# A change to a kernel

A Trainium2 kernel in raw Bass for eight cores. Each change is traced through the code before it is run; then its result is given, and at the end why.

## The inputs

From the reference program:

~~~python
D_MODEL = 2048
BATCH = 2
SEQ = 4096
DEPTH = 2
DEC_BATCH = 16
DEC_SEQ = 16
PAST_LEN = 2048
CHUNK = 64
N_MIXERS = 2
N_CONV_LAYERS = (DEPTH + 1) // 2
N_ATTN_LAYERS = DEPTH // 2
CONV_WIDTH = 31
CONV_STATE = CONV_WIDTH - 1
HEAD_DIM = 64
N_HEADS = D_MODEL // HEAD_DIM
N_KV_HEADS = N_HEADS // 8
GROUP = N_HEADS // N_KV_HEADS
QKV_DIM = (N_HEADS + 2 * N_KV_HEADS) * HEAD_DIM
WINDOW = 128
WIN_CHUNKS = WINDOW // CHUNK
BAND = WINDOW + CHUNK
N_BUCKETS = 32
MAX_DISTANCE = 128
D_FF = -(-8 * D_MODEL // (3 * 256)) * 256
EPS = 1e-6
kernel_name = "streaming_conformer_swa_sink_hybrid_step"
def setup_inputs(seed: int = 0) -> dict:
    key = jax.random.key(seed)
    ks = jax.random.split(key, 32)
    def nrm(k, shape, scale):
        return jax.random.normal(k, shape, jnp.float32) * scale
    D = D_MODEL
    return {
        "x_prompt": nrm(ks[0], (BATCH, SEQ, D), 1.0),
        "x_sample": nrm(ks[1], (DEC_BATCH, DEC_SEQ, D), 1.0),
        "c_prompt": nrm(ks[2], (BATCH, D), 1.0),
        "c_sample": nrm(ks[3], (DEC_BATCH, D), 1.0),
        "state_conv": nrm(ks[4], (N_CONV_LAYERS, DEC_BATCH, CONV_STATE, D), 0.5),
        "cache_win_k": nrm(ks[5], (N_ATTN_LAYERS, DEC_BATCH, WINDOW, N_KV_HEADS, HEAD_DIM), 1.0),
        "cache_win_v": nrm(ks[6], (N_ATTN_LAYERS, DEC_BATCH, WINDOW, N_KV_HEADS, HEAD_DIM), 1.0),
        "w_mod": nrm(ks[7], (DEPTH, D, 6 * D), 0.5 * D ** -0.5),
        "b_mod": nrm(ks[8], (DEPTH, 6 * D), 0.02),
        "norm_mix": 1.0 + nrm(ks[9], (DEPTH, D), 0.02),
        "norm_ffn": 1.0 + nrm(ks[10], (DEPTH, D), 0.02),
        "w_pw1": nrm(ks[11], (N_CONV_LAYERS, D, 2 * D), D ** -0.5),
        "b_pw1": nrm(ks[12], (N_CONV_LAYERS, 2 * D), 0.02),
        "w_dw": nrm(ks[13], (N_CONV_LAYERS, CONV_WIDTH, D), CONV_WIDTH ** -0.5),
        "b_dw": nrm(ks[14], (N_CONV_LAYERS, D), 0.02),
        "conv_ln_g": 1.0 + nrm(ks[15], (N_CONV_LAYERS, D), 0.02),
        "conv_ln_b": nrm(ks[16], (N_CONV_LAYERS, D), 0.02),
        "w_pw2": nrm(ks[17], (N_CONV_LAYERS, D, D), D ** -0.5),
        "b_pw2": nrm(ks[18], (N_CONV_LAYERS, D), 0.02),
        "w_qkv": nrm(ks[19], (N_ATTN_LAYERS, D, QKV_DIM), D ** -0.5),
        "b_qkv": nrm(ks[20], (N_ATTN_LAYERS, QKV_DIM), 0.02),
        "w_o": nrm(ks[21], (N_ATTN_LAYERS, N_HEADS * HEAD_DIM, D), (N_HEADS * HEAD_DIM) ** -0.5),
        "b_o": nrm(ks[22], (N_ATTN_LAYERS, D), 0.02),
        "attn_sinks": nrm(ks[23], (N_ATTN_LAYERS, N_HEADS), 1.0),
        "rel_bias_table": nrm(ks[24], (N_HEADS, N_BUCKETS), 0.5),
        "w_gu": nrm(ks[25], (DEPTH, D, 2 * D_FF), D ** -0.5),
        "w_down": nrm(ks[26], (DEPTH, D_FF, D), D_FF ** -0.5),
        "norm_out": 1.0 + nrm(ks[27], (D,), 0.02),
    }
~~~

## The kernel

This version passes the check below. Parts that the changes do not touch are left out, as marked.

~~~python
import numpy as np
import itertools
from collections import deque
import concourse.bass as bass
import concourse.mybir as mybir
from concourse.bass_utils import run_bass_kernel_spmd
from contextlib import ExitStack
F32 = mybir.dt.float32
BF16 = mybir.dt.bfloat16
U8 = mybir.dt.uint8
AF = mybir.ActivationFunctionType
ALU = mybir.AluOpType
D = 2048
KC = 16
DFF = 5632
NFF = 44
SEQ = 4096
NCORES = 8
EPS = 1e-6
NX = 1184
NH = 1216
NU = 1280
NHALF = 9
NQ = 1056
NKT = 1440
GRP = 8
SIZES = [8, 8, 8, 8, 4, 8]
FIRST = [0, 8, 16, 24, 32, 36]
VO = {}
# ... lines 30 to 32 left out
    VO[_n] = _o
    _o += _c
NVEC = _o
def t5_bucket_np(rel):
    nb = 16
    max_exact = 8
    ret = np.where(rel > 0, nb, 0)
    n = np.abs(rel)
    nf = np.maximum(n, 1).astype(np.float32)
    large = max_exact + (np.log(nf / max_exact) / np.float32(np.log(128 / max_exact)) * (nb - max_exact)).astype(np.int32)
    large = np.minimum(large, nb - 1)
    return ret + np.where(n < max_exact, n, large)
class Eng:
    def __init__(self, nc, eng, name, es):
        self.e = eng
        self.sem = es.enter_context(nc.semaphore(name))
        self.n = 0
        self.last = None
        self.marked = True
        self.seen = {}
    def emit(self, inst):
        self.last = inst
        self.marked = False
        return inst
    def tick(self):
        if not self.marked:
            self.n += 1
            self.last.then_inc(self.sem, 1)
            self.marked = True
        return (self.sem, self.n)
    def wait(self, *ts):
        for t in ts:
            if t is None:
                continue
            sem, v = t
            if v <= 0:
                continue
            k = id(sem)
            if self.seen.get(k, 0) >= v:
                continue
            self.e.wait_ge(sem, v)
            self.seen[k] = v
def build_nc():
    nc = bass.Bass("TRN2", target_bir_lowering=False, dynamic_dma_scratch_size=8192)
    dt_in = lambda n, s: nc.dram_tensor(n, list(s), F32, kind="ExternalInput").ap()
    dt_out = lambda n, s: nc.dram_tensor(n, list(s), F32, kind="ExternalOutput").ap()
# ... lines 79 to 106 left out
    tsc = nc.dram_tensor("tsc", [32, 16 * 257], F32)
    es = ExitStack()
    with es:
        sb = lambda n, s, d: es.enter_context(nc.sbuf_tensor(n, list(s), d))
        X = sb("X", (128, KC, NX), F32)
        HBraw = sb("HBraw", (128, KC * NH * 2), U8)
        UBraw = sb("UBraw", (128, KC * NX * 2), U8)
        RING = sb("RING", (128, NHALF * 2048), BF16)
        SCR = sb("SCR", (128, 23808), U8)
        VTs = sb("VTs", (128, NVEC), F32)
        MOD = sb("MOD", (128, 2, 96, 3), F32)
        AM = sb("AM", (128, KC, 3), F32)
        G1B = sb("G1B", (128, KC, 3), F32)
        M4 = sb("M4", (128, 32), BF16)
        ONESF = sb("ONESF", (128, 128), F32)
        ONESB = sb("ONESB", (128, 128), BF16)
        FLAG = sb("FLAG", (128, 1), F32)
        SCT = sb("SCT", (128, KC, 3), BF16)
        EPSC = sb("EPSC", (128, 1), F32)
        IDB = sb("IDB", (128, 128), BF16)
        NSK = sb("NSK", (128, 20), F32)
        MASKV = sb("MASKV", (128, 1), F32)
        NM = sb("NM", (128, 3, 4), F32)
        DEN = sb("DEN", (128, 3, 4), F32)
        RD = sb("RD", (128, 3, 4), F32)
        PB1 = sb("PB1", (128, 4, 192), BF16)
        BQ8 = sb("BQ8", (128, 16), F32)
        PSALL = es.enter_context(nc.psum_tensor("ps", [128, 4096], F32))
        PS = [PSALL[:, 512 * i:512 * i + 512] for i in range(8)]
        def carve(raw, off, shape, dtype):
            n = int(np.prod(shape[1:]))
            bs = 2 if dtype == BF16 else 4
            v = raw[:, off:off + n * bs].bitcast(dtype)
            if len(shape) == 3:
                v = v.rearrange("p (a b) -> p a b", b=shape[2])
            elif len(shape) == 4:
                v = v.rearrange("p (a b c) -> p a b c", b=shape[2], c=shape[3])
            return v
        HB = carve(HBraw, 0, (128, KC, NH), BF16)
        U = carve(UBraw, 0, (128, 2, NU), BF16)
        U4 = carve(UBraw, 5120, (128, 2, 4, NU), BF16)
        STB = carve(UBraw, 25600, (128, KC, 60), BF16)
        ZS = carve(UBraw, 0, (128, KC, NX), BF16)
        QT = carve(UBraw, 0, (128, 8, 2 * NQ), BF16)
        QTC = QT[:, :, 0:2048].rearrange("p n (c a q) -> p n c a q", a=2, q=64)
        QTS = QT[:, :, 2048:2 * NQ].rearrange("p n (b a q) -> p n b a q", a=2, q=16)
        QCH = [(0, 4), (4, 10), (10, 16)]
        ACTR = carve(UBraw, 0, (128, 16, NX), BF16)
        KVST = carve(UBraw, 33792, (128, 2, 256), F32)
        BKVB = carve(UBraw, 33792 + 2048, (128, 512), F32)
        XP = carve(SCR, 0, (128, KC, 32), F32)
        RSTD = carve(SCR, 2048, (128, NH), F32)
        T1 = carve(SCR, 6912, (128, NH), F32)
        T1B = carve(SCR, 16640, (128, NH), F32)
        SQ = carve(SCR, 11776, (128, 2, NH), BF16)
        KT = carve(SCR, 0, (128, 4, NKT), BF16)
        VTM = carve(SCR, 11520, (128, 21, 256), BF16)
        PB = [carve(SCR, 22272, (128, 4, 192), BF16), PB1[:]]
        TMPW = carve(HBraw, 0, (128, 2, 416), F32)
        PTS = carve(UBraw, 33792, (128, 2, 1024), BF16)
        UFs = carve(UBraw, 27520, (128, 2, 62), F32)
        OHS = carve(UBraw, 28160, (128, 255), F32)
        TBT = carve(UBraw, 29184, (128, 32), F32)
        TSB = carve(UBraw, 29312, (128, 256), F32)
        CTs = carve(UBraw, 30336, (128, KC, 3), F32)
        M4F = carve(UBraw, 30528, (128, 32), F32)
        Z = X
        ACCZ = carve(SCR, 0, (128, NX), F32)
        ACC2 = carve(SCR, 4736, (128, NX), F32)
        SQT = carve(SCR, 9472, (128, 2, 416), F32)
        TMP2 = carve(SCR, 17152, (128, 2, 416), F32)
        SG = carve(SCR, 20480, (128, 2, 416), F32)
        YS = carve(UBraw, 0, (128, 2, 4, 416), F32)
        DG = carve(SCR, 13568, (128, 2, 32, 32), BF16)
        SGC = carve(SCR, 17664, (128, 2, 512), F32)
        WP = carve(SCR, 21760, (128, 512), F32)
        HOLD = RING[:, 2048 * 5:2048 * 9].bitcast(F32)
        BG = HOLD[:, 0:1536].rearrange("p (b u k) -> p b u k", b=2, u=4)
        BGS = HOLD[:, 0:576].rearrange("p (u k) -> p u k", u=4)
        SS = HOLD[:, 1536:1536 + 2316].rearrange("p (b u k) -> p b u k", b=3, u=4)
        PE = Eng(nc, nc.tensor, "s_pe", es)
        ACT = Eng(nc, nc.scalar, "s_act", es)
        DVE = Eng(nc, nc.vector, "s_dve", es)
        SP = Eng(nc, nc.sync, "s_sp", es)
        POOL = Eng(nc, nc.gpsimd, "s_pool", es)
        ld_sem = es.enter_context(nc.semaphore("ld"))
        ld2_sem = es.enter_context(nc.semaphore("ld2"))
        tsc_sem = es.enter_context(nc.semaphore("tsc"))
        bg_sem = [es.enter_context(nc.semaphore(f"bg{i}")) for i in range(3)]
        st_sem = es.enter_context(nc.semaphore("st"))
        kvst_sem = [es.enter_context(nc.semaphore(f"kvst{i}")) for i in range(2)]
        uf_sem = [es.enter_context(nc.semaphore(f"uf{i}")) for i in range(2)]
        yst_sem = [es.enter_context(nc.semaphore(f"yst{i}")) for i in range(2)]
        slot_sem = [es.enter_context(nc.semaphore(f"slot{i}")) for i in range(NHALF)]
        xr_sem = [[es.enter_context(nc.semaphore(f"xr{t}_{q}")) for q in range(4)] for t in range(3)]
        cnt = {}
        def dma(engw, out, in_, sem):
            engw.e.dma_start(out=out, in_=in_).then_inc(sem, 16)
            cnt[id(sem)] = cnt.get(id(sem), 0) + 1
            return (sem, 16 * cnt[id(sem)])
        def mm(out, lhsT, rhs, start, stop, **kw):
            return PE.emit(nc.tensor.matmul(out, lhsT=lhsT, rhs=rhs, start=start, stop=stop, **kw))
        def act(out, in_, func, **kw):
            return ACT.emit(nc.scalar.activation(out=out, in_=in_, func=func, **kw))
        def barrier():
            ts = [PE.tick(), ACT.tick(), DVE.tick()]
            for e in (PE, ACT, DVE):
                e.wait(*ts)
            return ts
        plan = []
# ... lines 217 to 225 left out
        def wblock(name, src, nk):
            plan.append((name, nk, src[:, 0:nk, :], zone[0]))
        def whalves(name, src):
            plan.append((name + "a", 8, src[:, 0:8, :], zone[0]))
            plan.append((name + "b", 8, src[:, 8:16, :], zone[0]))
# ... lines 231 to 270 left out
        def ring_fill():
            while ring["next"] < len(plan):
# ... lines 273 to 287 left out
                ring["next"] += 1
        def ring_use(name):
            if plan[ring["use"]][2] is None:
                ring["use"] += 1
            i = ring["use"]
            assert plan[i][0] == name, (plan[i][0], name)
            PE.wait(ring["load"][i])
            ring["use"] += 1
            h, nk = place[i][0], plan[i][1]
            return RING[:, 2048 * h:2048 * h + 256 * nk].rearrange("p (k n) -> p k n", n=256), i
        def ring_release(i, refill=True):
            ring["free"][i] = [PE.tick()]
            if refill:
                ring_fill()
        def use_halves(name):
            (a, ai), (b, bi) = ring_use(name + "a"), ring_use(name + "b")
            return [(a, k) for k in range(8)] + [(b, k) for k in range(8)], (ai, bi)
# ... lines 305 to 329 left out
        DVE.emit(nc.vector.tensor_copy(out=M4[:], in_=M4F[:]))
        DVE.emit(nc.vector.memset(IDB[:], 0.0))
        DVE.emit(nc.vector.tensor_scalar(out=MASKV[:], in0=FLAG[:], scalar1=-1e30, scalar2=1e30, op0=ALU.mult, op1=ALU.add))
        DVE.emit(nc.vector.tensor_scalar_mul(out=NSK[:], in0=NSK[:], scalar1=-1.0))
        DVE.emit(nc.vector.tensor_scalar_mul(out=BQ8[:], in0=VTs[:, VO["bq"]:VO["bq"] + 16], scalar1=0.125))
# ... lines 335 to 341 left out
        DVE.emit(nc.vector.tensor_copy(out=TSB[0:32, 0:255], in_=PS[6][0:32, 0:255]))
        t_tsb = DVE.tick()
        barrier()
        bfree = [None] * 8
        def mod_block(li, b, bk=7):
            slot, bi = ring_use(f"mod{li}_{b}")
            bank = PS[bk]
            PE.wait(bfree[bk])
            for h in range(2):
                for k in range(KC):
                    mm(bank[:, 4 * h:4 * h + 3], slot[:, k, 128 * h:128 * h + 128], SCT[:, k, :], k == 0, k == KC - 1)
            ring_release(bi)
            DVE.wait(PE.tick())
            for h in range(2):
                n = 2 * b + h
                DVE.emit(nc.vector.tensor_scalar_add(out=MOD[:, li, n, :], in0=bank[:, 4 * h:4 * h + 3],
                                                     scalar1=VTs[:, VO["bmod"] + 96 * li + n:VO["bmod"] + 96 * li + n + 1]))
            bfree[bk] = DVE.tick()
        SEGH = [(0, 1184, 0), (1184, 1200, 1), (1200, 1216, 2)]
        def segs(lo, hi):
            out = []
            for (a, b_, bi) in [(0, 1152, 0), (1152, 1168, 1), (1168, 1184, 2)]:
                a2, b2 = max(lo, a), min(hi, b_)
                if a2 < b2:
                    out.append((a2, b2, bi))
            return out
        def rms_modulate(li, which, with_pre, part="all", banks=None):
# ... lines 369 to 384 left out
            if part != "apply":
                tp = PE.tick()
                ACT.wait(tp)
                for ti, (a, b_) in enumerate(tiles):
                    act(RSTD[:, a:b_], banks[ti][:, 0:b_ - a], AF.Sqrt, bias=EPSC[:, 0:1], scale=1.0 / D)
# ... lines 390 to 416 left out
        L0T = [(0, 384), (384, 384), (768, 416)]
# ... lines 418 to 422 left out
        def drain_behind(t=None):
            while behind and (t is None or behind[0][1] <= t):
                behind.popleft()[2]()
        def after_group(us):
            pe_groups[0] += 1
            while late and late[0][0] <= pe_groups[0]:
                late.popleft()[1]()
            credit[0] = min(credit[0] + us, 2.5)
            while behind and credit[0] >= behind[0][0]:
                credit[0] -= behind[0][0]
                behind.popleft()[2]()
        def flush_late():
            while late:
                late.popleft()[1]()
        def set_gb(bname, li, gch):
            DVE.emit(nc.vector.tensor_tensor(out=G1B[:], in0=MOD[:, li, gch:gch + 16, :],
                                             in1=VTs[:, VO[bname]:VO[bname] + 16].unsqueeze(2).to_broadcast([128, 16, 3]),
                                             op=ALU.mult))
            ACT.wait(DVE.tick())
        ep_free = [None, None]
        ep_n = [0]
        def epilogue_bias(li, n, xlo, zn, bk, tp, more=None, tmp=TMP2):
            e = ep_n[0] % 2
            ep_n[0] += 1
            ACT.wait(tp, ep_free[e])
            for (a, b_, bi) in segs(xlo, xlo + zn):
                act(tmp[:, e, a - xlo:b_ - xlo], PS[bk][:, a - xlo:b_ - xlo], AF.Identity,
                    scale=MOD[:, li, 32 + n, bi:bi + 1], bias=G1B[:, n, bi:bi + 1])
            bfree[bk] = ACT.tick()
            DVE.wait(bfree[bk], more)
            DVE.emit(nc.vector.tensor_tensor(out=X[:, n, xlo:xlo + zn], in0=X[:, n, xlo:xlo + zn],
                                             in1=tmp[:, e, 0:zn], op=ALU.add))
            ep_free[e] = DVE.tick()
            return ep_free[e]
        def epilogue_gate(li, n, xlo, zn, bk, tp):
            DVE.wait(tp)
            for (a, b_, bi) in segs(xlo, xlo + zn):
                DVE.emit(nc.vector.scalar_tensor_tensor(out=X[:, n, a:b_], in0=PS[bk][:, a - xlo:b_ - xlo],
                                                        scalar=MOD[:, li, 80 + n, bi:bi + 1], in1=X[:, n, a:b_],
                                                        op0=ALU.mult, op1=ALU.add))
            bfree[bk] = DVE.tick()
            return bfree[bk]
        class Norm:
            def __init__(self, raw, tiles, li, which, out=True):
                self.tiles, self.li, self.out = tiles, li, out
                self.rstd = carve(raw, 0, (128, NX), F32)
                self.sq = carve(raw, 4736, (128, 4, 416), BF16)
                self.tmp = carve(raw, 8064, (128, 3, 416), F32)
                self.ts = carve(raw, 13056, (128, 16, 32), F32), carve(raw, 15104, (128, 16, 32), F32)
                self.sqfree = [None] * 4
                self.tfree = [None] * 3
                self.nsq = 0
                self.nt = 0
                self.done = [0, 0, 0]
                self.hb_t = [[None] * KC for _ in range(3)]
                self.smp_t = None
                self.sh0, self.sc0 = (0, 16) if which == 0 else (48, 64)
                self.nv = (VO["nmix"] if which == 0 else VO["nffn"]) + 16 * li
                self.y_t = [None, None]
            def begin(self):
                DVE.emit(nc.vector.scalar_tensor_tensor(out=AM[:], in0=MOD[:, self.li, self.sc0:self.sc0 + 16, :], scalar=1.0,
                                                        in1=VTs[:, self.nv:self.nv + 16].unsqueeze(2).to_broadcast([128, 16, 3]),
                                                        op0=ALU.add, op1=ALU.mult))
                ACT.wait(DVE.tick())
            def square(self, n, t, tok):
                xlo, zn = self.tiles[t]
                i = self.nsq % 4
                while self.nsq - sum(self.done) >= 4:
                    late.popleft()[1]()
                self.nsq += 1
                ACT.wait(tok, self.sqfree[i])
                act(self.sq[:, i, 0:zn], X[:, n, xlo:xlo + zn], AF.Square)
                ta = ACT.tick()
                late.append((pe_groups[0] + 2, lambda: self.add(t, i, ta)))
            def add(self, t, i, ta):
                xlo, zn = self.tiles[t]
                PE.wait(ta, bfree[t])
                mm(PS[t][:, 0:zn], ONESB[:], self.sq[:, i, 0:zn], self.done[t] == 0, self.done[t] == KC - 1)
                self.sqfree[i] = PE.tick()
                self.done[t] += 1
                if self.done[t] == KC:
                    self.factors(t, self.sqfree[i])
            def factors(self, t, tp):
                xlo, zn = self.tiles[t]
                r = self.rstd[:, xlo:xlo + zn]
                ACT.wait(tp)
                act(r, PS[t][:, 0:zn], AF.Ln, bias=EPSC[:, 0:1], scale=1.0 / D)
                bfree[t] = ACT.tick()
# ... lines 511 to 548 left out
            def need(self, t, k):
                drain_behind(t)
                PE.wait(self.hb_t[t][k], self.smp_t if t == 2 else None)
            def final(self, t, q, tr):
                xlo, zn = self.tiles[t]
                i = self.nt % 2
                self.nt += 1
                DVE.wait(tr, self.y_t[i])
                for c in range(4 * q, 4 * q + 4):
                    DVE.emit(nc.vector.scalar_tensor_tensor(out=YS[:, i, c % 4, 0:zn], in0=X[:, c, xlo:xlo + zn],
                                                            scalar=VTs[:, VO["nout"] + c:VO["nout"] + c + 1],
                                                            in1=self.rstd[:, xlo:xlo + zn], op0=ALU.mult, op1=ALU.mult))
                SP.wait(DVE.tick())
                self.y_t[i] = dma(SP, yT.rearrange("(c p) t -> p c t", p=128)[:, 4 * q:4 * q + 4, xlo - 128:xlo - 128 + zn],
                                  YS[:, i, :, 0:zn], yst_sem[i])
        def tile_outer(blocks, tiles, body):
            for t in range(3):
                for slot, bi, n0 in blocks:
                    for n in (n0, n0 + 1):
                        body(slot, n, t)
                    if t == 2:
                        ring_release(bi)
# ... lines 571 to 661 left out
        DVE.emit(nc.vector.memset(U[:, :, 1276:NU], 0.0))
        tiles1 = [(0, 512), (512, 1024), (1024, NH)]
        ctiles = [(0, 384), (384, 384), (768, 416)]
        UL = NU - 24
        afree = [None, None]
        gfree = [None, None]
        sgfree = [None, None]
        uf_t = [None, None]
        cfree = [None, None, None]
        sqfree = [None, None]
        u4_t = {}
        conv_t = {}
        ncv = 0
        kk = 0
        def pw1_chunk(c):
            nonlocal kk
            cb = c % 2
            slot, bi = ring_use(f"pw1_{c}")
            for (a, b_) in tiles1:
                ncols = b_ - a
                ba, bgt = PS[kk % 2], PS[2 + kk % 2]
                PE.wait(afree[kk % 2], gfree[kk % 2])
                for k in range(KC):
                    mm(ba[:, 0:ncols], slot[:, k, 0:128], HB[:, k, a:b_], k == 0, k == KC - 1)
                tpa = PE.tick()
                for k in range(KC):
                    mm(bgt[:, 0:ncols], slot[:, k, 128:256], HB[:, k, a:b_], k == 0, k == KC - 1)
                tpg = PE.tick()
                ACT.wait(tpg, sgfree[kk % 2])
                act(SGC[:, kk % 2, 0:ncols], bgt[:, 0:ncols], AF.Sigmoid, bias=VTs[:, VO["bpg"] + c:VO["bpg"] + c + 1])
                gfree[kk % 2] = ACT.tick()
                DVE.wait(gfree[kk % 2], tpa)
                ba_s = VTs[:, VO["bpa"] + c:VO["bpa"] + c + 1]
                def glu(out, lo, hi):
                    DVE.emit(nc.vector.scalar_tensor_tensor(out=out, in0=ba[:, lo:hi], scalar=ba_s,
                                                            in1=SGC[:, kk % 2, lo:hi], op0=ALU.add, op1=ALU.mult))
                if a < 1024:
                    glu(U[:, cb, a:b_], 0, ncols)
                    if a == 512 and c == KC - 1:
                        late_shift(c)
                else:
                    glu(U[:, cb, 1024:1184], 0, 160)
                    glu(U[:, cb, 1214:1230], 160, 176)
                    glu(U[:, cb, 1260:1276], 176, 192)
                    DVE.wait(uf_t[cb])
                    glu(UFs[:, cb, 0:30], 130, 160)
                    glu(UFs[:, cb, 30:62], 160, 192)
                afree[kk % 2] = DVE.tick()
                sgfree[kk % 2] = afree[kk % 2]
                if a == 0:
                    DVE.wait(afree[kk % 2])
                    DVE.emit(nc.vector.tensor_scalar_mul(out=U[:, cb, 0:160], in0=U[:, cb, 0:160], scalar1=FLAG[:, 0:1]))
                kk += 1
            SP.wait(afree[(kk - 1) % 2])
            uf_t[cb] = dma(SP, ucT[128 * c:128 * c + 128, :], UFs[:, cb, :], uf_sem[cb])
            ring_release(bi)
        def shift_copies(c, lo, hi):
            cb = c % 2
            for j in range(4):
                for s in range(4):
                    DVE.emit(nc.vector.tensor_copy(out=U4[32 * s:32 * s + 32, cb, j, lo:hi],
                                                   in_=U[32 * j:32 * j + 32, cb, 8 * s + lo:8 * s + hi]))
        def taps(c):
            DVE.emit(nc.vector.tensor_tensor(out=DG[:, c % 2, :, :], in0=M4[:].unsqueeze(1).to_broadcast([128, 32, 32]),
                                             in1=WP[:, 32 * c:32 * c + 32].unsqueeze(2).to_broadcast([128, 32, 32]),
                                             op=ALU.mult))
        def late_shift(c):
            DVE.wait(DVE.tick(), conv_t[c - 2, 2])
            taps(c)
            shift_copies(c, 0, 1000)
        def shift_chunk(c):
            cb = c % 2
            DVE.emit(nc.vector.tensor_copy(out=U[:, cb, 1184:1276].rearrange("p (b t) -> p b t", t=46)[:, :, 0:30],
                                           in_=STB[:, c, :].rearrange("p (b t) -> p b t", t=30)))
            DVE.wait(DVE.tick(), conv_t.get((c - 2, 2)))
            if c < KC - 1:
                shift_copies(c, 0, UL)
                taps(c)
            else:
                shift_copies(c, 1000, UL)
            u4_t[c] = DVE.tick()
        def conv_chunk(c):
            PE.wait(u4_t[c])
            for t in range(3):
                conv_tile(c, t)
        def conv_tile(c, t):
            nonlocal ncv
            cb = c % 2
            for zlo, zn in (ctiles[t],):
                bank = PS[4 + t]
                PE.wait(cfree[t])
                for q in range(8):
                    for j in range(4):
                        mm(bank[32 * j:32 * j + 32, 0:384], DG[:, cb, 8 * j + q, :], U4[:, cb, j, zlo + 2 + q:zlo + 386 + q],
                           q == 0, q == 7, tile_position=(0, 32 * j))
                if zn > 384:
                    for q in range(8):
                        for j in range(4):
                            mm(bank[32 * j:32 * j + 32, 384:416], DG[:, cb, 8 * j + q, :],
                               U4[:, cb, j, 1184:1276].rearrange("p (b t) -> p b t", t=46)[:, :, q:q + 16],
                               q == 0, q == 7, tile_position=(0, 32 * j))
                conv_t[c, t] = PE.tick()
                bdw = VTs[:, VO["bdw"] + c:VO["bdw"] + c + 1]
                ACT.wait(conv_t[c, t], sqfree[ncv % 2])
                act(Z[:, c, zlo:zlo + zn], bank[:, 0:zn], AF.Identity, bias=bdw)
                act(SQT[:, ncv % 2, 0:zn], bank[:, 0:zn], AF.Square, bias=bdw)
                cfree[t] = ACT.tick()
                DVE.wait(cfree[t])
                if c == 0:
                    DVE.emit(nc.vector.tensor_copy(out=ACCZ[:, zlo:zlo + zn], in_=Z[:, c, zlo:zlo + zn]))
                    DVE.emit(nc.vector.tensor_copy(out=ACC2[:, zlo:zlo + zn], in_=SQT[:, ncv % 2, 0:zn]))
                else:
                    DVE.emit(nc.vector.tensor_tensor(out=ACCZ[:, zlo:zlo + zn], in0=ACCZ[:, zlo:zlo + zn],
                                                     in1=Z[:, c, zlo:zlo + zn], op=ALU.add))
                    DVE.emit(nc.vector.tensor_tensor(out=ACC2[:, zlo:zlo + zn], in0=ACC2[:, zlo:zlo + zn],
                                                     in1=SQT[:, ncv % 2, 0:zn], op=ALU.add))
                sqfree[ncv % 2] = DVE.tick()
                ncv += 1
        for c in range(KC):
            pw1_chunk(c)
            mod_block(0, 16 + c)
            shift_chunk(c)
            if c > 0:
                conv_chunk(c - 1)
            if c == 4:
                SP.wait(t_tsb)
# ... lines 788 to 791 left out
        ACT.wait(t_tsc)
        ap_t = {}
        rs_t = [None] * 3
        acc_t = [None] * 3
        sum_t = [None] * 3
        def stat_sums(t):
            zlo, zn = ctiles[t]
            PE.wait(acc_t[t], bfree[2 * (t % 2)], bfree[2 * (t % 2) + 1])
            mm(PS[2 * (t % 2)][:, 0:zn], ONESF[:], ACCZ[:, zlo:zlo + zn], True, True)
            mm(PS[2 * (t % 2) + 1][:, 0:zn], ONESF[:], ACC2[:, zlo:zlo + zn], True, True)
            sum_t[t] = PE.tick()
        def stat_factors(t):
            zlo, zn = ctiles[t]
            p0, p1 = PS[2 * (t % 2)][:, 0:zn], PS[2 * (t % 2) + 1][:, 0:zn]
            mean, rs, msq = ACCZ[:, zlo:zlo + zn], ACC2[:, zlo:zlo + zn], SQT[:, t % 2, 0:zn]
            DVE.wait(sum_t[t])
            DVE.emit(nc.vector.tensor_scalar_mul(out=mean, in0=p0, scalar1=1.0 / D))
            DVE.wait(DVE.tick())
            DVE.emit(nc.vector.tensor_tensor(out=msq, in0=mean, in1=mean, op=ALU.mult))
            DVE.wait(DVE.tick())
            DVE.emit(nc.vector.scalar_tensor_tensor(out=rs, in0=p1, scalar=1.0 / D, in1=msq,
                                                    op0=ALU.mult, op1=ALU.subtract))
            bfree[2 * (t % 2)] = bfree[2 * (t % 2) + 1] = DVE.tick()
            ACT.wait(DVE.tick())
            act(rs, rs, AF.Ln, bias=EPSC[:, 0:1])
            ACT.wait(ACT.tick())
            act(rs, rs, AF.Exp, scale=-0.5)
            rs_t[t] = ACT.tick()
        PE.wait(u4_t[KC - 1])
        for b in range(2):
            bfree[b], bfree[2 + b] = afree[b], gfree[b]
        for t in range(3):
            conv_tile(KC - 1, t)
            acc_t[t] = DVE.tick()
            if t > 0:
                stat_sums(t - 1)
                stat_factors(t - 1)
        stat_sums(2)
        for t in range(3):
            bfree[4 + t] = cfree[t]
        set_gb("bpw2", 0, 32)
        xr_t = {}
        def ln_apply(t, c):
            zlo, zn = L0T[t]
            z = Z[:, c, zlo:zlo + zn]
            POOL.wait(rs_t[t])
            DVE.wait(rs_t[t])
            if c % 4:
                POOL.emit(nc.gpsimd.tensor_tensor(out=z, in0=z, in1=ACCZ[:, zlo:zlo + zn], op=ALU.subtract))
                DVE.wait(POOL.tick())
            else:
                DVE.emit(nc.vector.tensor_tensor(out=z, in0=z, in1=ACCZ[:, zlo:zlo + zn], op=ALU.subtract))
                DVE.wait(DVE.tick())
            DVE.emit(nc.vector.tensor_tensor(out=z, in0=z, in1=ACC2[:, zlo:zlo + zn], op=ALU.mult))
            ACT.wait(DVE.tick())
            act(ZS[:, c, zlo:zlo + zn], z, AF.Silu, scale=VTs[:, VO["lng"] + c:VO["lng"] + c + 1],
                bias=VTs[:, VO["lnb"] + c:VO["lnb"] + c + 1])
            ap_t[t, c] = ACT.tick()
            SP.wait(ap_t[t, c])
            xr_t[t, c // 4] = dma(SP, X[:, c, zlo:zlo + zn], xv[:, c, 32 + zlo:32 + zlo + zn], xr_sem[t][c // 4])
        norm1 = Norm(SCR, L0T, 0, 1)
        ready = deque()
        def pw2_out(t, n, bk, tp):
            zlo, zn = L0T[t]
            return epilogue_bias(0, n, zlo, zn, bk, tp, xr_t[t, n // 4])
        blocks = [ring_use(f"pw2_{b}") for b in range(3)]
        waiting = []
        pk = 2
        for t, (zlo, zn) in enumerate(L0T):
            now = [(pk + n) % 8 for n in range(6)]
            pk += 6
            for c in range(KC):
                ln_apply(t, c)
                if t == 0 and c == 3:
                    stat_factors(2)
                if c < len(waiting):
                    ready.append((waiting[c][1], t - 1, pw2_out(*waiting[c])))
            for c in range(KC):
                PE.wait(ap_t[t, c])
                for n in range(6):
                    if c == 0:
                        PE.wait(bfree[now[n]])
                    mm(PS[now[n]][:, 0:zn], blocks[n // 2][0][:, c, 128 * (n % 2):128 * (n % 2) + 128],
                       ZS[:, c, zlo:zlo + zn], c == 0, c == KC - 1)
                    if c == KC - 1:
                        now[n] = (t, n, now[n], PE.tick())
            waiting = now
        for slot, bi in blocks:
            ring_release(bi)
        for args in waiting:
            ready.append((args[1], 2, pw2_out(*args)))
        norm1.begin()
        pk = 0
        def pw2_group(slot, n, t):
            nonlocal pk
            zlo, zn = L0T[t]
            bk = 3 + pk % 4
            pk += 1
            PE.wait(bfree[bk])
            for k in range(KC):
                mm(PS[bk][:, 0:zn], slot[:, k, 128 * (n % 2):128 * (n % 2) + 128], ZS[:, k, zlo:zlo + zn],
                   k == 0, k == KC - 1)
            norm1.square(n, t, pw2_out(t, n, bk, PE.tick()))
            if ready:
                norm1.square(*ready.popleft())
            after_group(1.3)
        for b in (3, 4):
            slot, bi = ring_use(f"pw2_{b}")
            for n in (2 * b, 2 * b + 1):
                for t in range(3):
                    pw2_group(slot, n, t)
            ring_release(bi)
        tile_outer([ring_use(f"pw2_{b}") + (2 * b,) for b in (5, 6, 7)], L0T, pw2_group)
        norm2 = Norm(UBraw, L0T, 1, 0)
        stage = ffn(0, L0T, norm1, norm2)
        next(stage)
        t_gate = DVE.tick()
        POOL.wait(t_gate)
# ... lines 910 to 922 left out
        def kv_bank():
            nonlocal kk
            bk = 3 + kk % 5
            kk += 1
            PE.wait(bfree[bk])
            return bk
        def kv_out(bank, rows, which, dsts):
            nonlocal so
            DVE.wait(kv_t[so % 2])
            DVE.emit(nc.vector.tensor_tensor(out=KVST[0:rows, so % 2, :], in0=bank[0:rows, 0:256],
                                             in1=BKVB[0:rows, 256 * which:256 * which + 256], op=ALU.add))
            SP.wait(DVE.tick())
            for r, dst in dsts:
                kv_t[so % 2] = dma(SP, dst, KVST[r:r + dst.shape[0], so % 2, :], kvst_sem[so % 2])
            so += 1
# ... lines 938 to 957 left out
        def v_group(hcol, rows, vs, dst=None):
# ... lines 959 to 974 left out
            after_group(1.5)
        def q_out(n, t, bk, tp):
            c0, c1 = QCH[t]
            w = 64 * (c1 - c0)
            ACT.wait(tp)
            parts = [(QTC[:, n // 2, c0:c1, n % 2, :], PS[bk][:, 0:w].rearrange("p (c q) -> p c q", q=64))]
            if t == 2:
                parts.append((QTS[:, n // 2, :, n % 2, :], PS[bk][:, w:w + 32].rearrange("p (b q) -> p b q", q=16)))
            for out, in_ in parts:
                act(out, in_, AF.Identity, scale=0.125, bias=BQ8[:, n:n + 1])
            bfree[bk] = q_t[n // 4] = ACT.tick()
        bg_t = {}
        def bias_load(g):
            for a2 in range(2):
                for par in range(2):
                    for q in range(0, 64, 16):
                        p = 64 * a2 + q
                        src = bass.AP(tsc, (8 * g + 2 * a2 + par) * 16 * 257 + 63 - q, [[256, 16], [4 * 16 * 257, 2], [1, 192]])
                        bg_t[g] = dma(SP, BG[p:p + 16, (3 - g) % 2, 2 * par:2 * par + 2, :], src, bg_sem[(3 - g) % 2])
        def bias_load_samples():
            for g in range(4):
                for a2 in range(2):
                    for par in range(2):
                        src = bass.AP(tsc, (8 * g + 2 * a2 + par) * 16 * 257 + 63, [[256, 16], [4 * 16 * 257, 2], [1, 144]])
                        p = 32 * g + 16 * a2
                        bg_t["s"] = dma(SP, BGS[p:p + 16, 2 * par:2 * par + 2, :], src, bg_sem[2])
# ... lines 1001 to 1004 left out
        def shape(i):
            g, qc = items[i]
            return (144, None) if g == "s" else (192, g)
        def sink_col(i):
            nk, g = shape(i)
            src = NSK[:, 16:20] if g is None else NSK[:, 4 * g:4 * g + 4]
            POOL.wait(tok.get(("m", i - 3)))
            POOL.emit(nc.gpsimd.tensor_copy(out=SS[:, i % 3, :, nk:nk + 1], in_=src.unsqueeze(2)))
            tok["k", i] = POOL.tick()
# ... lines 1014 to 1065 left out
        def take_pending():
            while pending:
                bk, f, args = pending.popleft()
                f(*args)
        def fill_bank():
            nonlocal fk
            bk = 6 + fk % 2
            fk += 1
            if any(p[0] == bk for p in pending):
                take_pending()
            PE.wait(bfree[bk])
            return bk
# ... lines 1078 to 1093 left out
        wo_ready = deque()
        def wo_out(n, t, bk, tp):
            xlo, zn = L1T[t]
            wo_ready.append((n, t, epilogue_bias(1, n, xlo, zn, bk, tp, None, TMPW)))
        def wo_products(rows, n, t, bank):
            c0, c1 = QCH[t]
            w = 64 * (c1 - c0)
            for k, (slot, kx) in enumerate(rows):
                mm(bank[:, 0:w], slot[:, kx, 128 * (n % 2):128 * (n % 2) + 128], QTC[:, k // 2, c0:c1, k % 2, :],
                   k == 0, k == KC - 1)
                yield k
            if t == 2:
                for k, (slot, kx) in enumerate(rows):
                    mm(bank[:, w:w + 32], slot[:, kx, 128 * (n % 2):128 * (n % 2) + 128], QTS[:, k // 2, :, k % 2, :],
                       k == 0, k == KC - 1)
# ... lines 1109 to 1126 left out
        def fill(us):
            filler[1] += us
            while filler[1] > 0:
                w = next(filler[0], "end")
                if w is None or w == "end":
                    filler[1] = 0.0
                    return
                filler[1] -= w
# ... lines 1135 to 1169 left out
        def least(i):
            nk, g = shape(i)
            b3, b2 = i % 3, 2 * (i % 2)
            DVE.wait(bfree[b2])
            if g is not None and items[i][1] < 2:
                v = SS[:, b3, :, 0:128 - 64 * items[i][1]]
                DVE.emit(nc.vector.tensor_scalar_add(out=v, in0=v, scalar1=MASKV[:, 0:1]))
                DVE.wait(DVE.tick())
            DVE.emit(nc.vector.tensor_reduce(out=NM[:, b3, :], in_=SS[:, b3, :, 0:nk + 1], axis=mybir.AxisListType.X, op=ALU.min))
            tok["b", i] = DVE.tick()
        def exps(i):
            nk, g = shape(i)
            b3 = i % 3
            ACT.wait(tok["b", i])
            for u in range(4):
                act(SS[:, b3, u, 0:nk + 1], SS[:, b3, u, 0:nk + 1], AF.Exp, scale=-1.0, bias=NM[:, b3, u:u + 1],
                    accum_out=DEN[:, b3, u:u + 1])
            tok["e", i] = ACT.tick()
        def inverse(i):
            DVE.wait(tok["e", i])
            DVE.emit(nc.vector.reciprocal(out=RD[:, i % 3, :], in_=DEN[:, i % 3, :]))
            tok["r", i] = DVE.tick()
        def probs(i):
            nk, g = shape(i)
            POOL.wait(tok["r", i], tok.get(("t", i - 2)))
            POOL.emit(nc.gpsimd.tensor_tensor(out=PB[i % 2][:, :, 0:nk], in0=SS[:, i % 3, :, 0:nk],
                                              in1=RD[:, i % 3, :].unsqueeze(2).to_broadcast([128, 4, nk]), op=ALU.mult))
            tok["m", i] = POOL.tick()
        PTB = PS[4][:, :].bitcast(BF16)
        def turned(i):
            nk, g = shape(i)
            PE.wait(tok["m", i], bfree[4])
            for u in range(4):
                for lo, hi, c in ((0, 128, 0), (64, 192, 512)) if nk == 192 else ((0, 128, 0), (128, 144, 512)):
                    PE.emit(nc.tensor.transpose(PTB[0:hi - lo, c + 128 * u:c + 128 * u + 128], PB[i % 2][:, u, lo:hi], IDB[:]))
            tok["t", i] = PE.tick()
        def turned_out(i):
            DVE.wait(tok["t", i], tok.get(("v", i - 2)))
            for rows, lo, hi in ((128, 0, 1024),) if shape(i)[0] == 192 else ((128, 0, 512), (16, 512, 1024)):
                DVE.emit(nc.vector.tensor_copy(out=PTS[0:rows, i % 2, lo:hi], in_=PTB[0:rows, lo:hi]))
            bfree[4] = tok["p", i] = DVE.tick()
        def product(i):
            nk, g = shape(i)
            x = items[i][1]
            P = PTS[:, i % 2, :]
            O = PS[5]
# ... lines 1216 to 1234 left out
        def outputs(i):
            nk, g = shape(i)
            x = items[i][1]
            if g is not None:
                out, w = QT[:, 2 * g:2 * g + 2, 128 * x:128 * x + 128], 128
            else:
                out, w = QT[:, :, 2048 + 32 * x:2080 + 32 * x], 32
            ACT.wait(tok["v", i])
            act(out, PS[5][:, 0:256].rearrange("p (n c) -> p n c", c=w), AF.Copy)
            bfree[5] = ACT.tick()
            if i >= 48 and items[i][1] in (3, 9, 15) and g is not None:
                att_t[{3: 0, 9: 1, 15: 2}[items[i][1]]] = [bfree[5]]
# ... lines 1247 to 1292 left out
        pk = 0
        def wo_group(rows, n, t):
            nonlocal pk
            xlo, zn = L1T[t]
            bk = 3 + pk % 5
            pk += 1
            PE.wait(bfree[bk])
            for k in wo_products(rows, n, t, PS[bk]):
                pass
            norm3.square(n, t, epilogue_bias(1, n, xlo, zn, bk, PE.tick()))
            if wo_ready:
                norm3.square(*wo_ready.popleft())
            after_group(1.3)
# ... lines 1306 to 1328 left out
_NC_CACHE = {}
def _host_inputs(inp):
# ... lines 1331 to 1352 left out
    bk = t5_bucket_np(rel)
# ... lines 1354 to 1359 left out
    def tile_w(W, nl):
        N = W.shape[1]
        return np.ascontiguousarray(W.reshape(nl, KC, 128, N // 256, 256).transpose(0, 3, 2, 1, 4).reshape(nl * (N // 256), 128, KC, 256))
# ... lines 1363 to 1370 left out
    shared = {
        "vecsT": vecsT, "wdwP": wdwP, "bkv": np.ascontiguousarray(b_qkv[2048:].reshape(1, 512)), "ohrel": ohrel,
        "tableT": np.ascontiguousarray(f(inp["rel_bias_table"]).T), "sinks": sinkl,
        "m4": np.tile(np.eye(32, dtype=np.float32), (4, 1)),
# ... lines 1375 to 1402 left out
def kernel(**inputs):
# ... lines 1404 to 1408 left out
    R = res.results
# ... lines 1410 to 1438 left out
~~~

## The check

Each version is built for the chip and then run in the instruction-level simulator with its race detector on. The run must end, and the outputs must be finite and agree with the reference within bounds. A version can fail by a data race, a semaphore race, a deadlock, NaN or inf, wrong values, a read of memory that it has not written, or a refusal by the build. The simulator fills memory that was never written with NaN and refuses most reads of bytes that still belong to an earlier tile.

## Change 1, to the kernel above

~~~diff
--- before.py
+++ after.py
@@ -146,7 +146,7 @@
         U = carve(UBraw, 0, (128, 2, NU), BF16)
         U4 = carve(UBraw, 5120, (128, 2, 4, NU), BF16)
         STB = carve(UBraw, 25600, (128, KC, 60), BF16)
-        ZS = carve(UBraw, 0, (128, KC, NX), BF16)
+        ZS = HB[:, :, 32:NH]
         QT = carve(UBraw, 0, (128, 8, 2 * NQ), BF16)
         QTC = QT[:, :, 0:2048].rearrange("p n (c a q) -> p n c a q", a=2, q=64)
         QTS = QT[:, :, 2048:2 * NQ].rearrange("p n (b a q) -> p n b a q", a=2, q=16)
@@ -466,9 +466,9 @@
             def __init__(self, raw, tiles, li, which, out=True):
                 self.tiles, self.li, self.out = tiles, li, out
                 self.rstd = carve(raw, 0, (128, NX), F32)
-                self.sq = carve(raw, 4736, (128, 4, 416), BF16)
-                self.tmp = carve(raw, 8064, (128, 3, 416), F32)
-                self.ts = carve(raw, 13056, (128, 16, 32), F32), carve(raw, 15104, (128, 16, 32), F32)
+                self.tmp = carve(raw, 4736, (128, 3, 416), F32)
+                self.ts = carve(raw, 9728, (128, 16, 32), F32), carve(raw, 11776, (128, 16, 32), F32)
+                self.sq = carve(raw, 13824, (128, 4, 416), BF16)
                 self.sqfree = [None] * 4
                 self.tfree = [None] * 3
                 self.nsq = 0
@@ -667,7 +667,7 @@
         gfree = [None, None]
         sgfree = [None, None]
         uf_t = [None, None]
-        cfree = [None, None, None]
+        cfree = {4: None, 5: None, 6: None}
         sqfree = [None, None]
         u4_t = {}
         conv_t = {}
@@ -729,6 +729,7 @@
             DVE.wait(DVE.tick(), conv_t[c - 2, 2])
             taps(c)
             shift_copies(c, 0, 1000)
+            u4_t["early"] = DVE.tick()
         def shift_chunk(c):
             cb = c % 2
             DVE.emit(nc.vector.tensor_copy(out=U[:, cb, 1184:1276].rearrange("p (b t) -> p b t", t=46)[:, :, 0:30],
@@ -743,45 +744,45 @@
         def conv_chunk(c):
             PE.wait(u4_t[c])
             for t in range(3):
-                conv_tile(c, t)
-        def conv_tile(c, t):
+                conv_tile(c, t, 4 + t)
+        def conv_tile(c, t, bk):
             nonlocal ncv
             cb = c % 2
-            for zlo, zn in (ctiles[t],):
-                bank = PS[4 + t]
-                PE.wait(cfree[t])
+            zlo, zn = ctiles[t]
+            bank = PS[bk]
+            PE.wait(cfree[bk])
+            for q in range(8):
+                for j in range(4):
+                    mm(bank[32 * j:32 * j + 32, 0:384], DG[:, cb, 8 * j + q, :], U4[:, cb, j, zlo + 2 + q:zlo + 386 + q],
+                       q == 0, q == 7, tile_position=(0, 32 * j))
+            if zn > 384:
                 for q in range(8):
                     for j in range(4):
-                        mm(bank[32 * j:32 * j + 32, 0:384], DG[:, cb, 8 * j + q, :], U4[:, cb, j, zlo + 2 + q:zlo + 386 + q],
+                        mm(bank[32 * j:32 * j + 32, 384:416], DG[:, cb, 8 * j + q, :],
+                           U4[:, cb, j, 1184:1276].rearrange("p (b t) -> p b t", t=46)[:, :, q:q + 16],
                            q == 0, q == 7, tile_position=(0, 32 * j))
-                if zn > 384:
-                    for q in range(8):
-                        for j in range(4):
-                            mm(bank[32 * j:32 * j + 32, 384:416], DG[:, cb, 8 * j + q, :],
-                               U4[:, cb, j, 1184:1276].rearrange("p (b t) -> p b t", t=46)[:, :, q:q + 16],
-                               q == 0, q == 7, tile_position=(0, 32 * j))
-                conv_t[c, t] = PE.tick()
-                bdw = VTs[:, VO["bdw"] + c:VO["bdw"] + c + 1]
-                ACT.wait(conv_t[c, t], sqfree[ncv % 2])
-                act(Z[:, c, zlo:zlo + zn], bank[:, 0:zn], AF.Identity, bias=bdw)
-                act(SQT[:, ncv % 2, 0:zn], bank[:, 0:zn], AF.Square, bias=bdw)
-                cfree[t] = ACT.tick()
-                DVE.wait(cfree[t])
-                if c == 0:
-                    DVE.emit(nc.vector.tensor_copy(out=ACCZ[:, zlo:zlo + zn], in_=Z[:, c, zlo:zlo + zn]))
-                    DVE.emit(nc.vector.tensor_copy(out=ACC2[:, zlo:zlo + zn], in_=SQT[:, ncv % 2, 0:zn]))
-                else:
-                    DVE.emit(nc.vector.tensor_tensor(out=ACCZ[:, zlo:zlo + zn], in0=ACCZ[:, zlo:zlo + zn],
-                                                     in1=Z[:, c, zlo:zlo + zn], op=ALU.add))
-                    DVE.emit(nc.vector.tensor_tensor(out=ACC2[:, zlo:zlo + zn], in0=ACC2[:, zlo:zlo + zn],
-                                                     in1=SQT[:, ncv % 2, 0:zn], op=ALU.add))
-                sqfree[ncv % 2] = DVE.tick()
-                ncv += 1
+            conv_t[c, t] = PE.tick()
+            bdw = VTs[:, VO["bdw"] + c:VO["bdw"] + c + 1]
+            ACT.wait(conv_t[c, t], sqfree[ncv % 2])
+            act(Z[:, c, zlo:zlo + zn], bank[:, 0:zn], AF.Identity, bias=bdw)
+            act(SQT[:, ncv % 2, 0:zn], bank[:, 0:zn], AF.Square, bias=bdw)
+            cfree[bk] = ACT.tick()
+            DVE.wait(cfree[bk])
+            if c == 0:
+                DVE.emit(nc.vector.tensor_copy(out=ACCZ[:, zlo:zlo + zn], in_=Z[:, c, zlo:zlo + zn]))
+                DVE.emit(nc.vector.tensor_copy(out=ACC2[:, zlo:zlo + zn], in_=SQT[:, ncv % 2, 0:zn]))
+            else:
+                DVE.emit(nc.vector.tensor_tensor(out=ACCZ[:, zlo:zlo + zn], in0=ACCZ[:, zlo:zlo + zn],
+                                                 in1=Z[:, c, zlo:zlo + zn], op=ALU.add))
+                DVE.emit(nc.vector.tensor_tensor(out=ACC2[:, zlo:zlo + zn], in0=ACC2[:, zlo:zlo + zn],
+                                                 in1=SQT[:, ncv % 2, 0:zn], op=ALU.add))
+            sqfree[ncv % 2] = DVE.tick()
+            ncv += 1
         for c in range(KC):
             pw1_chunk(c)
             mod_block(0, 16 + c)
             shift_chunk(c)
-            if c > 0:
+            if 0 < c < KC - 1:
                 conv_chunk(c - 1)
             if c == 4:
                 SP.wait(t_tsb)
@@ -794,6 +795,7 @@
         rs_t = [None] * 3
         acc_t = [None] * 3
         sum_t = [None] * 3
+        xr_t = {}
         def stat_sums(t):
             zlo, zn = ctiles[t]
             PE.wait(acc_t[t], bfree[2 * (t % 2)], bfree[2 * (t % 2) + 1])
@@ -817,26 +819,12 @@
             ACT.wait(ACT.tick())
             act(rs, rs, AF.Exp, scale=-0.5)
             rs_t[t] = ACT.tick()
-        PE.wait(u4_t[KC - 1])
-        for b in range(2):
-            bfree[b], bfree[2 + b] = afree[b], gfree[b]
-        for t in range(3):
-            conv_tile(KC - 1, t)
-            acc_t[t] = DVE.tick()
-            if t > 0:
-                stat_sums(t - 1)
-                stat_factors(t - 1)
-        stat_sums(2)
-        for t in range(3):
-            bfree[4 + t] = cfree[t]
-        set_gb("bpw2", 0, 32)
-        xr_t = {}
         def ln_apply(t, c):
             zlo, zn = L0T[t]
             z = Z[:, c, zlo:zlo + zn]
             POOL.wait(rs_t[t])
             DVE.wait(rs_t[t])
-            if c % 4:
+            if c % 2:
                 POOL.emit(nc.gpsimd.tensor_tensor(out=z, in0=z, in1=ACCZ[:, zlo:zlo + zn], op=ALU.subtract))
                 DVE.wait(POOL.tick())
             else:
@@ -849,59 +837,65 @@
             ap_t[t, c] = ACT.tick()
             SP.wait(ap_t[t, c])
             xr_t[t, c // 4] = dma(SP, X[:, c, zlo:zlo + zn], xv[:, c, 32 + zlo:32 + zlo + zn], xr_sem[t][c // 4])
+        set_gb("bpw2", 0, 32)
+        PE.wait(u4_t[KC - 2])
+        for b in range(2):
+            bfree[b], bfree[2 + b] = afree[b], gfree[b]
+        cfree[7] = bfree[7]
+        bank_at = iter((4, 7, 5, 4, 6, 7))
+        for t in range(3):
+            conv_tile(KC - 2, t, next(bank_at))
+            if t == 1:
+                stat_sums(0)
+                stat_factors(0)
+            if t == 2:
+                stat_sums(1)
+                for c in range(6, 11):
+                    ln_apply(0, c)
+            PE.wait(u4_t["early" if t < 2 else KC - 1])
+            conv_tile(KC - 1, t, next(bank_at))
+            acc_t[t] = DVE.tick()
+            if t == 1:
+                for c in range(6):
+                    ln_apply(0, c)
+        stat_sums(2)
+        for c in range(11, KC):
+            ln_apply(0, c)
+        for bk in (4, 5, 6, 7):
+            bfree[bk] = cfree[bk]
         norm1 = Norm(SCR, L0T, 0, 1)
-        ready = deque()
-        def pw2_out(t, n, bk, tp):
-            zlo, zn = L0T[t]
-            return epilogue_bias(0, n, zlo, zn, bk, tp, xr_t[t, n // 4])
-        blocks = [ring_use(f"pw2_{b}") for b in range(3)]
-        waiting = []
-        pk = 2
-        for t, (zlo, zn) in enumerate(L0T):
-            now = [(pk + n) % 8 for n in range(6)]
-            pk += 6
-            for c in range(KC):
-                ln_apply(t, c)
-                if t == 0 and c == 3:
-                    stat_factors(2)
-                if c < len(waiting):
-                    ready.append((waiting[c][1], t - 1, pw2_out(*waiting[c])))
-            for c in range(KC):
-                PE.wait(ap_t[t, c])
-                for n in range(6):
-                    if c == 0:
-                        PE.wait(bfree[now[n]])
-                    mm(PS[now[n]][:, 0:zn], blocks[n // 2][0][:, c, 128 * (n % 2):128 * (n % 2) + 128],
-                       ZS[:, c, zlo:zlo + zn], c == 0, c == KC - 1)
-                    if c == KC - 1:
-                        now[n] = (t, n, now[n], PE.tick())
-            waiting = now
-        for slot, bi in blocks:
-            ring_release(bi)
-        for args in waiting:
-            ready.append((args[1], 2, pw2_out(*args)))
-        norm1.begin()
         pk = 0
+        last = deque()
         def pw2_group(slot, n, t):
             nonlocal pk
             zlo, zn = L0T[t]
-            bk = 3 + pk % 4
+            bk = 3 + pk % 5
             pk += 1
             PE.wait(bfree[bk])
             for k in range(KC):
+                PE.wait(ap_t[t, k])
                 mm(PS[bk][:, 0:zn], slot[:, k, 128 * (n % 2):128 * (n % 2) + 128], ZS[:, k, zlo:zlo + zn],
                    k == 0, k == KC - 1)
-            norm1.square(n, t, pw2_out(t, n, bk, PE.tick()))
-            if ready:
-                norm1.square(*ready.popleft())
+            tp = PE.tick()
+            if n == 0 and t == 0:
+                stat_factors(1)
+                stat_factors(2)
+            if last:
+                norm1.square(*last.popleft())
+            if n < 8 and t < 2:
+                ln_apply(t + 1, 2 * n)
+                ln_apply(t + 1, 2 * n + 1)
+            last.append((n, t, epilogue_bias(0, n, zlo, zn, bk, tp, xr_t[t, n // 4])))
             after_group(1.3)
-        for b in (3, 4):
-            slot, bi = ring_use(f"pw2_{b}")
-            for n in (2 * b, 2 * b + 1):
-                for t in range(3):
-                    pw2_group(slot, n, t)
-            ring_release(bi)
+        tile_outer([ring_use(f"pw2_{b}") + (2 * b,) for b in range(4)], L0T, pw2_group)
+        slot, bi = ring_use("pw2_4")
+        for n in (8, 9):
+            for t in range(3):
+                pw2_group(slot, n, t)
+        ring_release(bi)
+        norm1.begin()
         tile_outer([ring_use(f"pw2_{b}") + (2 * b,) for b in (5, 6, 7)], L0T, pw2_group)
+        norm1.square(*last.popleft())
         norm2 = Norm(UBraw, L0T, 1, 0)
         stage = ffn(0, L0T, norm1, norm2)
         next(stage)
~~~

### Trace

1. The hunks in order.
 - `ZS = HB[:, :, 32:NH]`: ZS leaves UBraw for HBraw, columns 32 to 1216, still 1184 wide.
 - `Norm.__init__`: tmp moves to 4736–9728, ts to 9728–13824, sq to 13824–17152.
 - `cfree` becomes a dict keyed by bank.
 - `late_shift` records `u4_t["early"]`.
 - `conv_tile` takes a bank `bk`; `conv_chunk` passes 4+t.
 - The loop over c runs `conv_chunk` only for `0 < c < KC - 1`.
 - `xr_t` moves up; the old block of last convolutions and statistics goes.
 - `ln_apply` splits by `c % 2` between GpSimd and VectorE.
 - The tail interleaves convolutions 14 and 15, `stat_sums`, `stat_factors(0)` and `ln_apply(0, ·)`, over banks 4, 7, 5, 4, 6, 7.
 - pw2 becomes a `tile_outer` over four blocks, then block 4, then 5 to 7, with banks `3 + pk % 5`; `stat_factors(1)` and `stat_factors(2)` run inside its first group.

2. Is ZS in HB written while pw1 still reads HB? `ln_apply(0, c)` waits `rs_t[0]`, which follows `sum_t[0]`, a TensorE tick after every pw1 matmul. The Trainium skill's TensorE page says matmuls start and complete in program order, so that tick covers the reads. The ACT write waits the DVE tick that waited `rs_t[0]`. Closed.

3. Does norm1 overwrite ZS in HB before pw2 has read it? `factors(t)` follows `done[t] == KC`, so it follows the square of n=15 at t, which is issued after the pw2 matmuls of (15, t). Those are the last readers of ZS tile t, since `tile_outer` puts t outside. The destination columns in HB are left out. With columns xlo to xlo+zn, tile 1 writes 384–768, which meets ZS tile 0 (32–416) and tile 1 (416–800) only. With a shift of 32 it meets tile 1 alone. Either placement is behind the readers; the unseen line is not relied on further.

4. Norm's layout in SCR: squares may begin while ACC2 (4736–9472) is still read by `ln_apply`. sq at 13824–17152 overlays DG (13568–17664), read last by conv (15, 2). ACT waited `conv_t[15, 2]` in that tile before any square. TMP2 starts at 17152, so sq ends exactly there. rstd lies over ACCZ and is written by `factors(0)`, after all tile 1 and 2 applies have been issued. No overlap remains open from the visible lines.

5. Counters of the convolution tail. The loop runs chunks 0 to 13, so ncv is 42. Then (14,0) takes SQT slot 0, (15,0) slot 1, (14,1) slot 0, and `stat_factors(0)` writes msq to slot 0. (15,1) takes slot 1 and (14,2) slot 0. Can ACT's write for (14,2) meet the msq read? `stat_factors(0)` makes ACT wait the DVE tick after msq was read, ahead of (14,2) on ACT. Ordered. Slots 1 and 0 for the later `stat_factors(1)` and `(2)` meet no further ACT write.

6. Banks of the convolutions: (14,0) bank 4, (15,0) bank 7 behind `cfree[7] = bfree[7]` from `mod_block`, (14,1) bank 5, (15,1) bank 4 behind `cfree[4]`, (14,2) bank 6, (15,2) bank 7 behind `cfree[7]`. Six names for six calls. `bfree[4..7]` then take `cfree`, so every key exists.

7. `u4_t["early"]` covers the taps and U4 columns 0 to 1000 of chunk 15. Tile 0 reads up to 393 and tile 1 up to 777. Tile 2 waits `u4_t[KC - 1]`. `late_shift(15)` needs `conv_t[13, 2]`, set in the trip c=14. Enough.

8. Statistics banks. `stat_sums(t)` uses `PS[2 * (t % 2)]` and the next: t=0 banks 0 and 1, t=1 banks 2 and 3, t=2 banks 0 and 1. For t=2 it waits `bfree[0]` and `bfree[1]`, which `stat_factors(0)` set. For t=1 it waits the gfree values. So after `stat_sums(1)` bank 2 holds the sum and bank 3 the sum of squares of tile 1, unread.

9. Who reads banks 2 and 3, and when may they be overwritten? The only call is `stat_factors(1)`, inside `pw2_group` under `if n == 0 and t == 0:`, after the group's matmuls and `tp = PE.tick()`. The old tail called it before any pw2 matmul. The first group has `pk = 0`, so `bk = 3 + pk % 5` gives bank 3. It waits `PE.wait(bfree[3])`, but `bfree[3]` is still `gfree[1]`, set before the tail; only `stat_factors` would replace it, and it has not run. That wait is already satisfied and does not cover any read of tile 1's sums.

10. Following the first group: TensorE waits `ap_t[0, 0]`, long since due, and starts `mm(PS[3][:, 0:384], ..., start=True)`, which overwrites the sums of squares in columns 0–383, exactly the range of p1 for tile 1 (zn=384). The remaining k wait `ap_t[0, k]` up to k=15.

11. Could something hold DVE or PE in a safe order? `stat_factors(1)` begins `DVE.wait(sum_t[1])`, a tick from before the group. It reads p0 from bank 2 and p1 from bank 3. DVE issues it after its work for `ln_apply(0, 15)`. PE's matmul for k=15 waits `ap_t[0, 15]`, an ACT tick fed by that DVE multiply, and so comes after it as well. Neither the read of bank 3 waits `tp`, nor the matmul waits the read. Nothing orders them on any schedule. The PSUM page says unsynchronised TensorE writes and VectorE reads on one bank and quadrant collide. Even without overlap, a read after k=0 gets pw2 products for a variance.

12. Remaining places. `stat_factors(2)` reads banks 0 and 1, which pw2 (banks 3–7) does not touch; `add` uses bank t but waits `bfree[t]` and comes later. `ln_apply(1, 2n)` for n<8 is issued in the t=0 groups, ahead of the t=1 groups. `epilogue_bias` waits `xr_t[t, n // 4]`, all four loads of that quarter being issued. The GpSimd subtract has SBUF operands only. Four ring blocks of two halves take eight of nine; `ring_fill` and the zones are partly left out, so no claim is made on them.

13. Weighing: the moved reads of U4, SQT and HB close. The bank 3 fault is certain in the first pw2 group: TensorE writes the bank while VectorE's read of tile 1's sum of squares is unordered with it. Wrong values or NaN would follow from the clobbered variance, but the race detector should meet the access first. The forecast is a data race on PSUM bank 3.

Verdict before the run: it fails with a data race (chance of passing: 4 in 100).

### Result

The version failed with a data race.

~~~text
RaceCondition: Single-core race (core 0)
READ(SCR) without proper synchronization with prior op WRITE(SCR) which is DVE instruction #661, but this READ is only synchronized with DVE instructions through #660.
Prior Instruction I-6377 : DVE TensorTensor out=[dt.float32@SCR_set:[[5952, 128], [1, 384]]] in=[dt.float32@SCR_set:[[5952, 128], [1, 384]], dt.float32@X_set+16576:[[18944, 128], [1, 384]]] op=AluOpType.add 
Current Instruction I-6416 : DVE TensorTensor out=[dt.float32@SCR_set:[[5952, 128], [1, 384]]] in=[dt.float32@SCR_set:[[5952, 128], [1, 384]], dt.float32@X_set+17760:[[18944, 128], [1, 384]]] op=AluOpType.add 
~~~

## Trying a fix

The message names tile 0 of `ACCZ`: the writer I-6377 adds `X` at offset 16576 = 14 × 1184, chunk 14, and the reader I-6416 adds 17760 = 15 × 1184, chunk 15. The change calls `conv_tile(15, 0)` straight after `conv_tile(14, 0)`. VectorE then waits only for the ACT tick in `cfree[bk]`, which covers its work through #660 and not the add #661. Earlier, waits in `shift_chunk` stood between chunks. The repair here supplies a wait for VectorE's own last tick before the sums; in `conv_tile` it guards `ACCZ` and `ACC2` for every pair. Steps 9 to 11 found a second fault, also mended: the first pw2 group takes bank 3 before `stat_factors(1)` reads it. Starting `pk` at 1 gives banks 4, 5, 6, 7, then 3.

~~~diff
--- before.py
+++ after.py
@@ -768,5 +768,5 @@
             act(SQT[:, ncv % 2, 0:zn], bank[:, 0:zn], AF.Square, bias=bdw)
             cfree[bk] = ACT.tick()
-            DVE.wait(cfree[bk])
+            DVE.wait(cfree[bk], DVE.tick())
             if c == 0:
                 DVE.emit(nc.vector.tensor_copy(out=ACCZ[:, zlo:zlo + zn], in_=Z[:, c, zlo:zlo + zn]))
@@ -865,5 +865,5 @@
             bfree[bk] = cfree[bk]
         norm1 = Norm(SCR, L0T, 0, 1)
-        pk = 0
+        pk = 1
         last = deque()
         def pw2_group(slot, n, t):
~~~

`sqfree` has already marked the earlier adds, so the new wait counts a tick that comes before it on VectorE and cannot deadlock. The first four pw2 groups use banks 4 to 7, whose `bfree` comes from `cfree`; the fifth takes bank 3 behind the `bfree[3]` that `stat_factors(1)` set in the first group. The remaining risk is in left-out lines: where Norm writes HB, its moved regions and the ring's zones. Chance of passing: 80 in 100.

The patched version passed the check.

The pass bears out that the missing wait was the reported fault, and the wait cures it for the check; the version was not run on a chip. The new order of convolutions stays. No run tested `pk = 1` alone. One sentence of the cause is false here: "Earlier, waits in `shift_chunk` stood between chunks". In the passing kernel `shift_chunk(15)` runs before chunk 14's convolutions, so none stood between this pair.

## Why change 1 failed

On VectorE the check wants a wait that reaches the writer's tick, or an explicit drain, before a same-engine read-after-write: the run's message says that this read was synchronized only through #660, and the Trainium skill's VectorE page says that the DRAIN after every operation does not make such a read safe.

Before the change, adds to one tile lay three apart. There (15,0) reused the SQT slot of (14,1), and ACT's wait on `sqfree` passed on that later tick.

The page's measurement also lost its stale read with one VectorE operation in between. The ACC2 add lies between these two, so a chip would likely take no harm (not run).

On a chip. Only the checker objects to this; by the code and the pages no harm to the result on a chip follows (not run).

The trace in hindsight. The forecast of a data race was right, but by a wrong cause: the message names SCR, not PSUM.

Step 13, "The forecast is a data race on PSUM bank 3", is false as the first fault met: the reported pair comes before any pw2 group. Step 5 had the deciding numbers, ncv 42 with slot 0 for (14,0) and slot 1 for (15,0), but tested only SQT, never ACCZ.

The bank 3 hazard of steps 9 to 11 stands in the failing code, though no run shows it. The patched version lacks it, since the fifth group, the first on bank 3, waits the `bfree[3]` that `stat_factors(1)` set after its reads. Step 12's ring count rests partly on left-out lines.

To carry over. When a change brings two updates of one accumulator closer together on VectorE, recount which earlier tick the second update really waits, since a double-buffer token two trips old may have been the only cover.
